# A change to a kernel

A Trainium2 kernel in raw Bass. Each change is traced through the code before it is run; then its result is given, and at the end why.

## The inputs

From the reference program:

~~~python
D_MODEL = 2048
BATCH = 1
SEQ = 256
DEPTH = 1
MIX_WIDTH = D_MODEL
DIFF_WIDTH = MIX_WIDTH // 2
MLA_WIDTH = MIX_WIDTH - DIFF_WIDTH
DIFF_HEAD_DIM = 64
DIFF_V_DIM = 2 * DIFF_HEAD_DIM
DIFF_HEADS = DIFF_WIDTH // DIFF_V_DIM
DIFF_ROT_DIM = DIFF_HEAD_DIM // 4
ROPE_THETA = 500000.0
LAMBDA_INIT_STD = 0.1
MLA_V_DIM = 128
MLA_HEADS = MLA_WIDTH // MLA_V_DIM
MLA_NOPE_DIM = 128
MLA_ROPE_DIM = 64
MLA_ROPE_THETA = 10000.0
Q_LORA_RANK = D_MODEL // 4
KV_LORA_RANK = D_MODEL // 8
D_FF = 4 * D_MODEL
Q_BLOCK = 128
NORM_EPS = 1e-6
N_MOD = 6
DIFF_Q_COLS = DIFF_HEADS * 2 * DIFF_HEAD_DIM
DIFF_K_COLS = DIFF_HEADS * 2 * DIFF_HEAD_DIM
DIFF_V_COLS = DIFF_HEADS * DIFF_V_DIM
IN_COLS = DIFF_Q_COLS + DIFF_K_COLS + DIFF_V_COLS + Q_LORA_RANK + KV_LORA_RANK + MLA_ROPE_DIM
HEAD_DIM = 64
A_Q_HEADS = 12
A_KV_HEADS = 4
A_GROUP = A_Q_HEADS // A_KV_HEADS
WINDOW = 128
BLOCK = 128
B_HEADS = 12
C_HEADS = 4
C_HEAD_DIM = 128
MEM_TOKENS = 256
N_BRANCHES = 3
EPS = 1e-6
def setup_inputs(seed=0):
    out = dict(first_inputs(seed))
    for name, value in second_inputs(seed + 1).items():
        if name != "x":
            out[name + "_2"] = value
    return out
def setup_inputs(seed=0):
    import zlib
    import numpy as np
    out = dict(_drawn_inputs(seed))
    spreads = {}
    factors = {'g_norm_mix': 8.0,
     'lambda_q1': 46.634,
     'lambda_k1': 64.0,
     'lambda_q2': 8.0,
     'lambda_k2': 8.0,
     'g_diff_sub': 7.286,
     'g_q_a': 8.0,
     'g_kv_a': 8.0,
     'g_norm_ffn': 3.498,
     'g_final': 2.795,
     'norm_gain_2': 7.348,
     'mem_norm_gain_2': 8.0,
     'q_gain_a_2': 8.0,
     'k_gain_a_2': 8.0,
     'sinks_a_2': 64.0,
     'q_gain_b_2': 8.0,
     'k_gain_b_2': 8.0,
     'q_gain_c_2': 8.0,
     'k_gain_c_2': 8.0}
    for name, (base, spread) in spreads.items():
        noise = np.random.default_rng([zlib.crc32(name.encode()), seed]).standard_normal(out[name].shape)
        drawn = base * np.exp(spread * noise) if base else spread * noise
        out[name] = __import__('jax').numpy.asarray(drawn.astype(out[name].dtype))
    for name, factor in factors.items():
        out[name] = (out[name] * factor).astype(out[name].dtype)
    return out
~~~

## The kernel

This version passes the check below. Parts that the changes do not touch are left out, as marked.

~~~python
from collections import deque
from contextlib import ExitStack
import numpy as np
import concourse.bass as bass
from concourse import mybir
F32 = mybir.dt.float32
F32R = mybir.dt.float32r
I32 = mybir.dt.int32
ALU = mybir.AluOpType
ACT = mybir.ActivationFunctionType
AX = mybir.AxisListType.X
P = 128
D = 2048
EPS = 1e-6
LAM0 = 0.8 - 0.6 * float(np.exp(-0.0))
NRAW, NSPLIT = 4, 3
# ... lines 17 to 24 left out
class Queue:
    def __init__(self, sem):
        self.sem, self.n, self.items = sem, 0, []
    def put(self, fn, *waits, mark=True):
        flat = []
        for w in waits:
            flat += w if isinstance(w, list) else [w]
        self.items.append((flat, fn, self.sem if mark else None, 1))
        self.n += mark
        return (self.sem, self.n)
# ... lines 35 to 41 left out
    def tok(self):
        return (self.sem, self.n)
    def run(self, eng):
        seen = {}
        for waits, fn, sem, by in self.items:
            for s, v in waits:
                if v > seen.get(id(s), 0):
                    eng.wait_ge(s, v)
                    seen[id(s)] = v
            ins = fn(eng)
            if sem is not None:
                ins.then_inc(sem, by)
class Bank:
    def __init__(self, ap):
        self.ap, self.free, self.busy = ap, [], False
    def release(self, tokens):
        self.free, self.busy = tokens, False
class Lhs:
    def __init__(self, hi, lo, n):
        self.hi, self.lo, self.ready, self.free = hi, lo, [None] * (n // 2), []
# ... lines 62 to 64 left out
def build(nc, ctx, a, out):
    def sb(name, shape, dt=F32, scope=ctx):
        return scope.enter_context(nc.sbuf_tensor(name, shape, dt))
    def sem(name):
        return ctx.enter_context(nc.semaphore(name))
    PE, AC, DV, PO = (Queue(sem(f"s_{n}")) for n in ("pe", "act", "dve", "pool"))
    SP = Queue(None)
    xf_dram = nc.dram_tensor("xf_scratch", (2 * P, D), F32, kind="Internal").ap()
    lhsA = Lhs(sb("lhsA_hi", [P, 16, 256], F32R), sb("lhsA_lo", [P, 16, 256], F32R), 16)
# ... lines 74 to 84 left out
    mkT = sb("mkT", [P, 4, 256])
# ... lines 86 to 95 stand in the diff
    used = [0]
# ... lines 97 to 100 left out
    turn = {}
# ... lines 102 to 126 stand in the diff
    raw_sem = [[sem(f"s_raw{i}"), 0] for i in range(NRAW)]
    raw_free = [[] for _ in range(NRAW)]
    state = dict(load=0, split=0, nsplit=0, unit=0)
    landed, halves, read = {}, {}, {}
    def load_to(i):
        while state["load"] < min(i, len(plan)):
# ... lines 133 to 135 left out
            landed[j] = SP.dma(dst, src.rearrange("(k p) n -> p k n", p=P), raw_sem[j % NRAW], raw_free[j % NRAW])
            state["load"] += 1
    def consume():
        j = state["split"]
        kind, _, n, what = plan[j]
        load_to(j + NRAW)
        src = raw[:, j % NRAW, 0:2 * n]
        if kind == "w":
            s = state["nsplit"]
            hi, lo = whi[:, s % NSPLIT, 0:2 * n], wlo[:, s % NSPLIT, 0:2 * n]
            free = read[s - NSPLIT] if s >= NSPLIT else []
            t_hi = AC.put(lambda e: e.activation(hi, src, ACT.Copy), landed[j], free)
            t_lo = DV.put(lambda e: e.tensor_tensor(lo, src, hi.bitcast(F32), ALU.subtract), landed[j], t_hi, free)
            halves[j] = (s, t_lo)
            raw_free[j % NRAW] = [t_lo]
            state["nsplit"] += 1
        else:
            raw_free[j % NRAW] = [ada_part(src, landed[j], *what)]
        state["split"] += 1
        if sums_due and j >= sums_due[0][0]:
            ada_reduce(*sums_due.popleft()[1])
        load_to(j + 1 + NRAW)
    def consume_to(i):
        while state["split"] < min(i, len(plan)):
            consume()
    def ahead_of(j):
        i = j + 1
        while i < len(plan) and plan[i][0] == "a":
# ... lines 164 to 181 stand in the diff
            pair = i + u["k_off"] // 2
            while lhs.ready[pair] is None:
                pump(1, 3)
            for kk in range(2):
                k = 2 * i + kk
                ka = k + u["k_off"]
# ... lines 188 to 202 left out
        lhs.free = [tok]
# ... lines 204 to 206 left out
    def rsqrt(ss, n, scale, dst, *waits):
        v, y, t = (x[:, 0:n] for x in nwt)
        k = DV.put(lambda e: e.tensor_scalar(v, ss, scale, EPS, ALU.mult, ALU.add), *waits)
# ... lines 210 to 217 left out
    def split_from(bank, n_k, scales, lhs, k0, tok, extra=()):
# ... lines 219 to 230 left out
    def turn_rows(bank, blocks, *waits):
        for i, src in enumerate(blocks):
            o = bank.ap[:, i * P:i * P + P]
            tok = PE.put(lambda e, o=o, s=src: e.transpose(o, s, ident), *waits, bank.free, mark=i == len(blocks) - 1)
        return tok
    def evac2(par, tok, n, dst, *waits, scale=None):
        s0 = 1.0 if scale is None else scale[0]
        t0 = AC.put(lambda e: e.activation(dst[:, 0, :], G[2 * par][:, 0:n], ACT.Copy, scale=s0), tok, *waits)
        if scale is None:
            t1 = DV.put(lambda e: e.tensor_copy(dst[:, 1, :], G[2 * par + 1][:, 0:n]), tok, *waits)
        else:
            t1 = DV.put(lambda e: e.tensor_scalar(dst[:, 1, :], G[2 * par + 1][:, 0:n], scale[1], None, ALU.mult),
                        tok, *waits)
        gfree[par] = [t0, t1]
        return [t0, t1]
    lhs_mem = Lhs(None, None, 16)
    lhs_q, lhs_kv, lhs_f, lhs_yz, lhs_y = (Lhs(None, None, n) for n in (4, 2, 16, 16, 16))
    def mix(us, adas, first=0):
        built = []
        total = sum((k[1] if isinstance(k, tuple) else k) // 2 for *_, k, _ in us)
        at = done = 0
        for w, c0, n, K, lhs in us:
            k_off, K = K if isinstance(K, tuple) else (0, K)
            u = dict(n=n, K=K, lhs=lhs, tiles=[], k_off=k_off)
            for k0 in range(0, K, 2):
                u["tiles"].append(len(plan))
                plan.append(("w", w[(k_off + k0) * P:(k_off + k0 + 2) * P, c0:c0 + n], n, None))
                at += 1
                while done < len(adas) and done * total < len(adas) * at:
                    ada(*adas[done])
                    done += 1
            built.append(u)
        return built
    def parts(cs):
        return [(c, k0) for c in cs for k0 in range(0, 16, 2)]
# ... lines 266 to 277 stand in the diff
                    parts([20, 21, 22, 23]) if g == 0 else [])
# ... lines 279 to 298 left out
    early = ExitStack()
    acc = [Bank(sb(f"acc{i}", [P, 2, 512], F32, early)) for i in range(2)]
    region = sb("region", [P, 11264], F32, early)
    start = ExitStack()
    accs, sums_due = deque(), deque()
    ada_done = {}
# ... lines 305 to 310 left out
        for kk in range(2):
# ... lines 312 to 325 left out
    def ada_token(c):
# ... lines 327 to 342 stand in the diff
                    tok = PE.put(lambda e, i=i, m=m: e.matmul(T.ap[:, m:m + 1], b.ap[:, i, P * m:P * m + P],
# ... lines 344 to 347 left out
            dst, bias = mods[:, c4:c4 + 4], vec[:, c4:c4 + 4]
# ... lines 349 to 354 left out
            else:
# ... lines 356 to 362 stand in the diff
        misc.append(c)
        return q.dma(dst, src, c, *waits)
# ... lines 365 to 382 left out
    T.free = [k]
# ... lines 384 to 393 left out
    k = DV.put(lambda e: e.tensor_tensor(vec[:, V_GG:V_GG + 16], vec[:, V_GG:V_GG + 16], vec[:, V_N2:V_N2 + 16],
# ... lines 395 to 402 stand in the diff
    t_m = load(AC, ms[:, :, :], a["mem_2"][0].rearrange("(t p) d -> p t d", p=P))
    posi = small[:, used[0]:used[0] + 2].bitcast(I32)
    used[0] += 2
# ... lines 406 to 412 stand in the diff
    sink = sm(12)
    t_sink = load(AC, sink, a["sinks_a_2"].to_broadcast([P, 12]))
# ... lines 415 to 421 stand in the diff
        k = DV.put(lambda e, t=t: e.tensor_scalar(ang[:, 40 * t:40 * t + 40], inv, posf[:, t:t + 1], None, ALU.mult),
# ... lines 423 to 446 left out
    ssx, ssm, rx, rm = sm(4), sm(4), sm(2), sm(2)
    consume_to(4)
    for src, ss, tl in ((ms, ssm, t_m), (xs, ssx, t_x)):
        for t in range(2):
            for q in range(2):
                kx = AC.put(lambda e, t=t, q=q, src=src, ss=ss: e.activation(
                    hn_sq.ap[:, :], src[:, t, 1024 * q:1024 * q + 1024], ACT.Square,
# ... lines 454 to 460 stand in the diff
# ... lines 461 to 467 left out
    t_rm = k
    for t in range(2):
# ... lines 470 to 476 stand in the diff
        sq = sq_.ap[:, 0:n * width].rearrange("p (n w) -> p n w", w=width)
# ... lines 478 to 490 left out
    hns = [Bank(sm(32)) for _ in range(2)]
# ... lines 492 to 498 stand in the diff
                                                    b.ap[:, :], ACT.Copy, scale=vec[:, V_KGC:V_KGC + 1]), k, t_vec)
# ... lines 500 to 503 left out
    par, tok = run(u_mem[0])
    r = take(rows)
# ... lines 506 to 512 stand in the diff
    def modulated(j, src, src_tok, sec, ready=None):
# ... lines 514 to 520 stand in the diff
        for i in range(2):
            kk = 2 * j + i
# ... lines 523 to 533 left out
        lhsA.ready[j] = tl
    for j in range(8):
        bg.append(modulated(j, [xs[:, t, (2 * j + i) * P:(2 * j + i + 1) * P] for i in range(2) for t in range(2)],
# ... lines 537 to 555 stand in the diff
            sin = trig[:, t, c0 + half:c0 + 2 * half].rearrange("p (a w) -> p a w", a=1).to_broadcast([P, segs, half])
# ... lines 557 to 564 left out
    def normed(r, ks, n, d0, extra=()):
# ... lines 566 to 573 left out
        for t in range(2):
# ... lines 575 to 580 stand in the diff
    def g_kvlat(r, ks):
        kr = rope(r.ap[:, :, 256:288].rearrange("p t (s w) -> p t s w", s=1),
                  r.ap[:, :, 288:320].rearrange("p t (s w) -> p t s w", s=1), 1, 32, 16, ks)
# ... lines 584 to 598 stand in the diff
            split_from(b, 2, [vec[:, c0 + i:c0 + i + 1] for i in range(2)], lhs, k0, tok, [lhsA.free, t_vec])
    def g_qk(r, ks, dst, h0, scale, name):
        v = r.ap[:, :, 0:512].rearrange("p t (s w) -> p t s w", w=64)
        k = rope(v[:, :, :, 0:8], v[:, :, :, 8:16], 8, 8, 0, ks)
# ... lines 603 to 640 stand in the diff
                    pb.ap[:, i, :], b.ap[:, 256 * t:256 * t + 256], ACT.Exp, bias=m.ap[:, i:i + 1],
# ... lines 642 to 647 left out
        for t in range(2):
            kt = DV.put(lambda e, t=t: e.tensor_scalar(pb.ap[:, 2 + t, :], pb.ap[:, 2 + t, :], s.ap[:, 2 + t:3 + t], None,
                                                       ALU.mult), k)
            kt = DV.put(lambda e, t=t: e.scalar_tensor_tensor(out=pb.ap[:, t, :], in0=pb.ap[:, t, :],
# ... lines 652 to 665 stand in the diff
                    O.ap[:, P * t:P * t + P], pt.ap[:, 256 * i + P * t:256 * i + P * t + P],
# ... lines 667 to 669 left out
        dst = oro[:, :, P * h:P * h + P]
        k = DV.put(lambda e: e.tensor_copy(dst, O.ap[:, 0:256].rearrange("p (t d) -> p t d", t=2)), tok, fence)
        for t in range(2):
# ... lines 673 to 681 stand in the diff
            b = rd[:, 8 * t:8 * t + 8].rearrange("p (h a) -> p h a", a=1).to_broadcast([P, 8, P])
# ... lines 683 to 695 stand in the diff
                                           start=True, stop=False), b.free, t_of["qn"], t_of["kn"], mark=False)
            tok = PE.put(lambda e, t=t: e.matmul(b.ap[:, 256 * t:256 * t + 256],
# ... lines 698 to 705 stand in the diff
        km = DV.put(lambda e: e.reduce_max(m.ap[:, 0:2], b.ap[:, :].rearrange("p (a b) -> p a b", a=2), AX),
                    tok, m.free)
        km = DV.put(lambda e: e.tensor_scalar(m.ap[:, 0:2], m.ap[:, 0:2], -scale, None, ALU.mult), km)
# ... lines 709 to 715 left out
# ... lines 716 to 734 stand in the diff
            o = dst[:, t, d0:d0 + dh]
# ... lines 736 to 742 left out
        O.release([k])
# ... lines 744 to 750 stand in the diff
        yield
        split_from(T, 2, [1.0, 1.0], lhsA, 8 + 2 * p, tok)
    def row_unit(u, **kw):
        par, tok = run(u, **kw)
        r = take(rows)
        return r, evac2(par, tok, u["n"], r.ap[:, :, 0:u["n"]], r.free)
    def sum_parts(u, c0, dst, *waits):
        par, tok = u
        gfree[par] = [DV.put(lambda e, t=t: e.tensor_tensor(dst[:, t, :], G[2 * par + t][:, :],
                                                            part[:, t, c0:c0 + 512], ALU.add),
                             tok, t_of["part", c0], *waits) for t in range(2)]
        return gfree[par]
    for i in range(6):
        par, tok = run(u_h0[i], width=3)
# ... lines 765 to 840 stand in the diff
        par, tok = run(u, **kw)
# ... lines 842 to 857 left out
        gfree[par] = fr
        x_tok[j] = toks
    def norm_rows(dst, *waits):
        k = DV.put(lambda e: e.reduce_sum(dst, ssr.rearrange("p (t j) -> p t j", j=4), AX), *waits)
        return rsqrt(dst, 2, 1.0 / D, dst, k)
    for j in range(4):
        add_in(u_out[j], j, gt, True, lambda j=j: ada_token(8 + j))
    drain()
    k = norm_rows(rr1, [t_of["ssr", j] for j in range(4)])
    lhsA.ready = [None] * 8
# ... lines 868 to 870 left out
        kr = [AC.put(lambda e: e.activation(r.ap[:, 0, :], xc[0], ACT.Copy, scale=rr1[:, 0:1]), k_rr, r.free, x_tok[jc]),
              DV.put(lambda e: e.tensor_scalar(r.ap[:, 1, :], xc[1], rr1[:, 1:2], None, ALU.mult), k_rr, r.free,
                     x_tok[jc])]
# ... lines 874 to 878 left out
    for c in range(12, 20):
# ... lines 880 to 891 stand in the diff
# ... lines 892 to 899 left out
# ... lines 900 to 906 stand in the diff
# ... lines 907 to 919 left out
        lhs_f.ready = [None] * 8
# ... lines 921 to 935 left out
    rfin, r2, r2h, rx2 = sm(2), sm(2), sm(2), sm(2)
    drain()
# ... lines 938 to 947 left out
# ... lines 948 to 953 stand in the diff
    mid = ExitStack()
# ... lines 955 to 968 left out
        par, tok = run(u)
# ... lines 970 to 979 left out
        gfree[par] = fr
        t_of["z"] = k
    def unit2(name):
        u = u_2[name]
        par, tok = run(u)
        r = take(rows)
        return r, evac2(par, tok, u["n"], r.ap[:, :, 0:u["n"]], r.free, t_r2, scale=r2s)
# ... lines 987 to 998 stand in the diff
# ... lines 999 to 1023 left out
    def g_c(r, ks, h0, off, also=()):
# ... lines 1025 to 1030 left out
    def forget(r, ks):
# ... lines 1032 to 1034 left out
        kk = DV.put(lambda e: e.tensor_scalar(fe, fl, -1.0, None, ALU.mult), k)
        kk = DV.put(lambda e: e.tensor_tensor(fe, fe, fl, ALU.max), kk)
        kk = AC.put(lambda e: e.activation(fe, fe, ACT.Exp, scale=-1.0), kk)
        kk = AC.put(lambda e: e.activation(fe, fe, ACT.Ln, bias=1.0), kk)
        return k, kk
    def g_f(k, kk):
# ... lines 1041 to 1047 stand in the diff
        yield
# ... lines 1049 to 1055 stand in the diff
        maps = [(0, 128), (128, 256)]
# ... lines 1057 to 1099 left out
        ks = ke
# ... lines 1101 to 1104 left out
        else:
# ... lines 1106 to 1119 stand in the diff
                O.ap[:, 64 * n:64 * n + 64], pt.ap[:, c0:c0 + P], vals[:, i, v0:v0 + 64], start=i == 0,
# ... lines 1121 to 1129 left out
# ... lines 1130 to 1145 stand in the diff
        yield
# ... lines 1147 to 1150 left out
        r, ks = unit2(f"a{i}")
        bg.append(g_a(r, ks, i))
    par, tok = run(u_2["va"])
    t_va = evac2(par, tok, 256, va, t_r2, fence, scale=r2s)
    drain(width=1)
# ... lines 1156 to 1159 left out
    r, ks = unit2("fc")
    drain()
# ... lines 1162 to 1166 left out
    r, ks = unit2("c1")
    bg.append(g_c(r, ks, 2, 0))
    for i in range(2):
        for n, dst, col, nm in (("q", qbT, V_QGB, "qbT"), ("k", kbT, V_KGB, "kbT")):
            r, ks = unit2(f"{n}b{i}")
            bg.append(g_b(r, ks, dst, 3 * i, col, nm))
        par, tok = run(u_2[f"vb{i}"])
        t_vb = evac2(par, tok, 384, vb[:, :, 384 * i:384 * i + 384], t_r2, fence, scale=r2s)
    drain()
# ... lines 1176 to 1179 left out
        par, tok = run(u)
        ks = [AC.put(lambda e, t=t: e.activation(b.ap[:, t, :], G[2 * par + t][:, :], ACT.Tanh, scale=r2h[:, t:t + 1]),
                     tok, b.free, t_r2) for t in range(2)]
        gfree[par] = ks
        b.tok = ks
# ... lines 1185 to 1189 left out
    drain()
    for p in range(3, 8):
        bg.append(turn_z(2 * p))
    drain()
    fence = [PE.tok(), AC.tok(), DV.tok(), PO.tok()]
# ... lines 1195 to 1198 left out
    xo = [Bank(sb(f"xo{i}", [P, 2, 512], F32, late)) for i in range(2)]
# ... lines 1200 to 1206 stand in the diff
            yield
# ... lines 1208 to 1210 left out
        b.tok = PO.dma(b.ap[:, :, :], xf_dram.rearrange("(t p) d -> p t d", p=P)[:, :, 512 * j:512 * j + 512],
                       xcnts[j % 2], b.free, fence)
# ... lines 1213 to 1244 left out
    drain()
    ocnt = [sem("s_out"), 0]
    for j in range(4):
        par, tok = run(u_o2[j])
# ... lines 1249 to 1252 left out
        b.free = [SP.dma(out[0].rearrange("(t p) d -> p t d", p=P)[:, :, 512 * j:512 * j + 512], b.ap[:, :, :], ocnt,
                         [k])]
# ... lines 1255 to 1308 left out
~~~

## The check

Each version is built for the chip and then run in the instruction-level simulator with its race detector on. The run must end, and the outputs must be finite and agree with the reference within bounds. A version can fail by a data race, a semaphore race, a deadlock, NaN or inf, wrong values, a read of memory that it has not written, or a refusal by the build. The simulator fills memory that was never written with NaN and refuses most reads of bytes that still belong to an earlier tile. The race detector takes semaphore waits and drains, with what follows from them, as order. Queue order serves between TensorE's matmuls and transposes, except in the row-tile case below; on another engine it does not order a compute instruction's write after an earlier compute instruction's read, whatever the distance. It also counts as data races, when nothing orders them, two engines on one PSUM bank and 32-partition quadrant, reads included; two matmuls from different row tiles of one tiling mode into one bank and quadrant; and two Pool instructions in which different Q7 cores both read or both write the same 16 partitions, the cores being counted from each operand's start partition. A wait on an engine's compute instruction covers its earlier compute instructions. Most reads of SBUF or PSUM bytes last written under another tensor's name are refused, padding included.

## Change 1, to the kernel above

~~~diff
--- before.py
+++ after.py
@@ -86,10 +86,13 @@
     mv = sb("mv", [P, 2, 512])
     hn_sq = Bank(sb("hn_sq", [P, 1024]))
     trig = sb("trig", [P, 2, 80])
+    SQ = [hn_sq]
     rot = [sb(f"rot{i}", [P, 128]) for i in range(4)]
     G = [ctx.enter_context(nc.psum_tensor(f"g{i}", [P, 512], F32)) for i in range(4)]
     gfree = [[], []]
+    GB = [Bank(g) for g in G]
     S0, S1, T, O = (Bank(ctx.enter_context(nc.psum_tensor(n, [P, 512], F32))) for n in ("pS0", "pS1", "pT", "pO"))
+    SB, TB, OB, SOB = [S0, S1], [T], [O], [S0, S1, O]
     ident = cst[:, C_ID:C_ID + 128]
     ones = cst[:, C_ONE:C_ONE + 128]
     tri = cst[:, C_U:C_U + 256]
@@ -102,25 +105,42 @@
     def nxt(ring):
         turn[id(ring)] = turn.get(id(ring), -1) + 1
         return ring[turn[id(ring)] % len(ring)]
-    def grab(b):
-        if isinstance(b, list):
-            b = nxt(b)
+    def grab(ring):
+        while all(b.busy for b in ring):
+            yield
+        b = nxt(ring)
         while b.busy:
-            yield
+            b = nxt(ring)
         b.busy = True
         return b
+    def grab2(ring):
+        while sum(not b.busy for b in ring) < 2:
+            yield
+        b = yield from grab(ring)
+        c = yield from grab(ring)
+        return b, c
     def idle(ring):
         while True:
             b = nxt(ring)
             if not b.busy:
                 return b
-    def take(b):
-        if isinstance(b, list):
-            b = nxt(b)
+    def take(ring):
+        while all(b.busy for b in ring):
+            pump(1, 4)
+        b = nxt(ring)
         while b.busy:
-            pump(1, 4)
+            b = nxt(ring)
         b.busy = True
         return b
+    def lend():
+        for i, b in enumerate(GB):
+            b.free = list(gfree[i // 2])
+        SB.extend(GB[0:2])
+        TB.append(GB[2])
+        OB.append(GB[3])
+    def give_back():
+        for ring in (SB, TB, OB):
+            ring[:] = [b for b in ring if b not in GB]
     plan = []
     def ada(c, k0):
         plan.append(("a", a["w_ada"][0, k0 * P:(k0 + 2) * P, 512 * c:512 * c + 512], 512, (c, k0)))
@@ -164,18 +184,38 @@
             i += 1
         return i + 1
     bg = deque()
+    started, counts, t_of = set(), {}, {}
     def pump(n=1, width=2):
         for _ in range(n):
-            for g in list(bg)[:width]:
-                if next(g, "end") == "end":
-                    bg.remove(g)
-    def drain(upto=None, width=2):
-        while bg and (upto is None or upto in bg):
+            live = 0
+            for g in list(bg):
+                if live < width or g in started:
+                    started.add(g)
+                    live += 1
+                    if next(g, "end") == "end":
+                        bg.remove(g)
+    def spare():
+        if state["split"] < len(plan) and plan[state["split"]][0] == "a":
+            consume()
+    def drain(width=2):
+        while bg:
             pump(1, width)
+            spare()
+    def mark(name, tok):
+        counts[name] = counts.get(name, 0) + 1
+        t_of[name] = tok
+    def need(name, n):
+        while counts.get(name, 0) < n:
+            yield
     def run(u, steps=1, width=2):
         par = state["unit"] % 2
         state["unit"] += 1
         lhs, n, K = u["lhs"], u["n"], u["K"]
+        for b in GB[2 * par:2 * par + 2]:
+            while b.busy:
+                pump(1, 4)
+            gfree[par] = gfree[par] + b.free
+            b.free = []
         for i, j in enumerate(u["tiles"]):
             consume_to(ahead_of(j))
             s, t_lo = halves[j]
@@ -266,12 +306,15 @@
     w_mkv, w_in, w_out = a["w_mem_kv_2"][0], a["w_in"][0], a["w_out"][0]
     u_mem = mix([(w_mkv, 0, 512, 16, lhs_mem), (w_mkv, 512, 512, 16, lhs_mem)], parts([0, 4, 1, 5]))
     A_ = lhsA
-    u_h0 = mix([(w_in, 512 * i, 512, (0, 8), A_) for i in range(6)], parts([2, 6, 3, 7]))
-    u_in = mix([(w_in, 3072, 512, 16, A_), (w_in, 3584, 320, 16, A_)]
-               + [(w_in, 512 * i, 512, (8, 8), A_) for i in range(6)], parts([12, 16, 13, 17, 14]))
-    u_q = mix([(a["w_q_b"][0], 384 * i, 384, 4, lhs_q) for i in range(4)]
-              + [(a["w_kv_b"][0], 512 * i, 512, 2, lhs_kv) for i in range(4)], parts([18, 15, 19]))
-    u_out = mix([(w_out, 512 * i, 512, 16, A_) for i in range(4)], parts([8, 9, 10, 11]))
+    u_h0 = mix([(w_in, 512 * i, 512, (0, 8), A_) for i in range(5)], parts([2, 6, 3, 7]))
+    u_h0 += mix([(w_in, 2560, 512, (0, 8), A_)], parts([12])[:4])
+    u_in = mix([(w_in, 512 * i, 512, (8, 8), A_) for i in range(6)], parts([12, 16, 13])[4:])
+    u_in += mix([(w_in, 3072, 512, 16, A_), (w_in, 3584, 320, 16, A_)], parts([17]))
+    u_q = mix(sum([[(a["w_q_b"][0], 384 * i, 384, 4, lhs_q), (a["w_kv_b"][0], 512 * i, 512, 2, lhs_kv)]
+                   for i in range(4)], []), parts([14]))
+    for part_ in parts([8, 9, 10, 11]):
+        ada(*part_)
+    u_out = mix([(w_out, 512 * i, 512, 16, A_) for i in range(4)], parts([18, 15, 19]))
     u_f1, u_f2 = [], []
     for g in range(4):
         u_f1 += mix([(a["w_ff1"][0], 512 * (4 * g + i), 512, 16, A_) for i in range(4)],
@@ -327,16 +370,16 @@
         while c not in ada_done:
             ada_reduce(*sums_due.popleft()[1])
         return ada_done[c]
-    gate = {}
+    gate_bias = {}
     def ada_reduce(c, b):
-        take(T)
+        T = take(TB)
         if c // 4 in (2, 5):
             j = c % 4
             for i in range(2):
                 tok = PE.put(lambda e, i=i: e.matmul(T.ap[:, :], ones, b.ap[:, i, :], start=i == 0, stop=i == 1),
                              b.tok, T.free, t_cst)
-            dst = gate["ap"][:, 512 * j:512 * j + 512]
-            ada_done[c] = DV.put(lambda e: e.tensor_tensor(dst, T.ap[:, :], dst, ALU.add), tok, gate["bias"][c // 4])
+            dst = gt[:, 512 * j:512 * j + 512]
+            ada_done[c] = DV.put(lambda e: e.tensor_tensor(dst, T.ap[:, :], dst, ALU.add), tok, gate_bias[c // 4])
         else:
             for m in range(4):
                 for i in range(2):
@@ -356,7 +399,8 @@
                 ada_done[c] = t
         T.release([ada_done[c]])
         b.free = [tok]
-    vrow = region[:, 4096:4352]
+    vrow = region[:, 10240:10496]
+    gt = region[:, 0:2048]
     misc = []
     def load(q, dst, src, *waits):
         c = [sem(f"s_ld{len(misc)}"), 0]
@@ -395,8 +439,8 @@
                                          ALU.mult), k)
     t_vec = DV.put(lambda e: e.tensor_scalar(vec[:, V_QGC:V_QGC + 1], vec[:, V_QGC:V_QGC + 1], 128.0 ** -0.5, None,
                                              ALU.mult), k)
-    xs = region[:, 0:4096].rearrange("p (t d) -> p t d", t=2)
-    ms = region[:, 4864:8960].rearrange("p (t d) -> p t d", t=2)
+    xs = region[:, 6144:10240].rearrange("p (t d) -> p t d", t=2)
+    ms = region[:, 0:4096].rearrange("p (t d) -> p t d", t=2)
     lhs_mem.hi = sb("lhsM_hi", [P, 16, 256], F32R, start)
     lhs_mem.lo = sb("lhsM_lo", [P, 16, 256], F32R, start)
     t_x = load(AC, xs[:, :, :], a["x"][0].rearrange("(t p) d -> p t d", p=P))
@@ -406,7 +450,7 @@
     pcnt = [sem("s_pos"), 0]
     for t in range(2):
         t_pos = AC.dma(posi[:, t:t + 1], a["positions"][0, t * P:t * P + P].rearrange("(p a) -> p a", a=1), pcnt)
-    lamv = region[:, 4352:4608].rearrange("p (a b) -> p a b", a=4)
+    lamv = region[:, 10496:10752].rearrange("p (a b) -> p a b", a=4)
     lcnt = [sem("s_lam"), 0]
     for i, n in enumerate(("lambda_q1", "lambda_k1", "lambda_q2", "lambda_k2")):
         t_lam = AC.dma(lamv[:, i, :], a[n].to_broadcast([P, 64]), lcnt)
@@ -415,7 +459,7 @@
     bfor = sm(12)
     t_bfor = load(AC, bfor, a["b_forget_2"].to_broadcast([P, 12]))
     posf, ang = sm(2), sm(80)
-    red = [region[:, 4608:4688], region[:, 4688:4768]]
+    red = [region[:, 10752:10832], region[:, 10832:10912]]
     inv = cst[:, C_INV:C_INV + 40]
     k = DV.put(lambda e: e.tensor_copy(posf, posi), t_pos)
     for t in range(2):
@@ -454,7 +498,7 @@
                     accum_out=ss[:, 2 * t + q:2 * t + q + 1]), tl, [AC.tok()])
     hn_sq.free = [kx]
     def mem_turned(j):
-        b = yield from grab((S0, S1, O)[j % 3])
+        b = yield from grab(SOB)
         tok = turn_rows(b, [ms[:, t, (2 * j + i) * P:(2 * j + i + 1) * P] for i in range(2) for t in range(2)], t_m, t_cst)
         yield
         split_from(b, 2, [vec[:, V_MN + 2 * j + i:V_MN + 2 * j + i + 1] for i in range(2)], lhs_mem, 2 * j, tok,
@@ -470,7 +514,7 @@
         t_xs = PO.put(lambda e, t=t: e.tensor_scalar(xs[:, t, :], xs[:, t, :], rx[:, t:t + 1], None, ALU.mult), k)
     def heads_norm(r, segs, width, tok, off=0):
         st = yield from grab(hns)
-        sq_ = yield from grab(hn_sq)
+        sq_ = yield from grab(SQ)
         n = 2 * segs
         ss, rr = st.ap[:, 0:n], st.ap[:, 16:16 + n]
         v = r.ap[:, :, off:off + segs * width].rearrange("p t (s w) -> p t s w", w=width)
@@ -492,7 +536,7 @@
     def mem_keys(r, tok):
         yield from heads_norm(r, 4, 128, tok)
         for j in range(2):
-            b = yield from grab((S0, S1)[j])
+            b = yield from grab(SB)
             k = turn_rows(b, [r.ap[:, t, (2 * j + i) * P:(2 * j + i + 1) * P] for i in range(2) for t in range(2)], r.norm)
             yield
             k2 = AC.put(lambda e, b=b, j=j: e.activation(mkT[:, 2 * j:2 * j + 2, :].rearrange("p a b -> p (a b)"),
@@ -506,7 +550,7 @@
     ks = evac2(par, tok, 512, r.ap, t_rm, r.free, scale=(rm[:, 0:1], rm[:, 1:2]))
     bg.append(mem_keys(r, ks))
     par, tok = run(u_mem[1])
-    t_mv = evac2(par, tok, 512, mv, t_rm, scale=(rm[:, 0:1], rm[:, 1:2]))
+    t_of["mv"] = evac2(par, tok, 512, mv, t_rm, scale=(rm[:, 0:1], rm[:, 1:2]))
     consume_to(state["split"] + 1)
     for c in (0, 4, 1, 5):
         ada_token(c)
@@ -514,7 +558,7 @@
         cs = [4 * sec + (sec // 2) * 4 + j // 2, 4 * sec + (sec // 2) * 4 + 4 + j // 2]
         while any(c not in ada_done for c in cs):
             yield
-        b = yield from grab((S0, S1, O)[j % 3])
+        b = yield from grab(SOB)
         tok = turn_rows(b, src, src_tok)
         yield
         tm = yield from grab(tmps)
@@ -537,19 +581,20 @@
                             [t_xs], 0))
     fence = [PE.tok(), AC.tok(), DV.tok(), PO.tok()]
     start.close()
-    region2 = sb("region2", [P, 8192], F32, early)
-    part = region[:, 4864:11008].rearrange("p (t d) -> p t d", t=2)
+    att = ExitStack()
+    region2 = sb("region2", [P, 8192], F32, att)
+    part = region[:, 0:6144].rearrange("p (t d) -> p t d", t=2)
+    oro = region[:, 2048:6144].rearrange("p (t d) -> p t d", t=2)
+    vm = region[:, 6144:8192].rearrange("p (t d) -> p t d", t=2)
+    qnT = region[:, 8192:10240].rearrange("p (h q) -> p h q", h=8)
+    qrT = region[:, 10240:11264].rearrange("p (h q) -> p h q", h=4)
     qT, kT = (region2[:, 2048 * i:2048 * i + 2048].rearrange("p (h q) -> p h q", h=8) for i in range(2))
     dv = region2[:, 4096:6144].rearrange("p (t d) -> p t d", t=2)
-    krT = region2[:, 6144:6400]
-    lat = region2[:, 6400:7936].rearrange("p (t d) -> p t d", t=2)
-    qnT, knT = (region[:, 2048 * i:2048 * i + 2048].rearrange("p (h q) -> p h q", h=8) for i in range(2))
-    vm = region[:, 4096:6144].rearrange("p (t d) -> p t d", t=2)
-    oro = region[:, 6144:10240].rearrange("p (t d) -> p t d", t=2)
-    qrT = region[:, 10240:11264].rearrange("p (h q) -> p h q", h=4)
+    lat = region2[:, 6144:7680].rearrange("p (t d) -> p t d", t=2)
+    knT = region2[:, 6144:8192].rearrange("p (h q) -> p h q", h=8)
+    krT = hn_sq.ap[:, 0:256]
     lhs_q.hi, lhs_q.lo = lhsA.hi[:, 8:12, :], lhsA.lo[:, 8:12, :]
     lhs_kv.hi, lhs_kv.lo = lhsA.hi[:, 12:14, :], lhsA.lo[:, 12:14, :]
-    t_of = {}
     def rope(x1, x2, segs, half, c0, tok):
         for t in range(2):
             cos = trig[:, t, c0:c0 + half].rearrange("p (a w) -> p a w", a=1).to_broadcast([P, segs, half])
@@ -575,6 +620,7 @@
             k = DV.put(lambda e, t=t: e.tensor_scalar(lat[:, t, d0:d0 + n], r.ap[:, t, 0:n], rq[:, t:t + 1], None,
                                                       ALU.mult), k, fence)
         t_of["lat", d0] = k
+        mark("lat", k)
     def g_lat(r, ks):
         yield from normed(r, ks, 512, 0)
         r.release([t_of["lat", 0]])
@@ -584,15 +630,15 @@
         kr = PO.put(lambda e: e.tensor_copy(r.ap[:, :, 320:384], r.ap[:, :, 256:320]), kr)
         yield from normed(r, ks, 256, 512)
         yield
-        yield from grab(S1)
-        tok = turn_rows(S1, [r.ap[:, t, 256:384] for t in range(2)], kr)
-        yield
-        t_of["krT"] = AC.put(lambda e: e.activation(krT[:, :], S1.ap[:, 0:256], ACT.Copy), tok, fence)
-        S1.release([t_of["krT"]])
+        b = yield from grab(SB)
+        tok = turn_rows(b, [r.ap[:, t, 256:384] for t in range(2)], kr)
+        yield
+        mark("krT", AC.put(lambda e: e.activation(krT, b.ap[:, 0:256], ACT.Copy), tok, hn_sq.free))
+        b.release([t_of["krT"]])
         r.release([tok, t_of["lat", 512]])
     def latents_turned():
-        for p, b in enumerate((S0, S1, T)):
-            take(b)
+        for p in range(3):
+            b = take(SB)
             lhs, c0, k0 = (lhs_q, V_QA + 2 * p, 2 * p) if p < 2 else (lhs_kv, V_KVA, 0)
             tok = turn_rows(b, [lat[:, t, (2 * p + i) * P:(2 * p + i + 1) * P] for i in range(2) for t in range(2)],
                             t_of["lat", 0], t_of["lat", 512])
@@ -603,38 +649,37 @@
         yield
         yield
         for p in range(2):
-            b = yield from grab((S0, S1)[p])
+            b = yield from grab(SB)
             tok = turn_rows(b, [r.ap[:, t, (2 * p + i) * P:(2 * p + i + 1) * P] for i in range(2) for t in range(2)], k)
             yield
             o = dst[:, h0 + 2 * p:h0 + 2 * p + 2, :].rearrange("p a b -> p (a b)")
             kk = AC.put(lambda e, o=o, b=b: e.activation(o, b.ap[:, :], ACT.Copy, scale=scale), tok, fence)
             b.release([kk])
-            t_of[name] = kk
+            mark(name, kk)
         r.release([tok])
     mx = [sm(4) for _ in range(4)]
     sums = [sm(4) for _ in range(4)]
     mxb = [Bank(x) for x in mx]
     smb = [Bank(x) for x in sums]
     def diff_head(h):
-        yield from grab(S0)
-        yield from grab(S1)
+        yield from need("qT", 4)
+        yield from need("kT", 4)
+        yield from need("dv", 2)
+        bs = yield from grab2(SB)
         m = yield from grab(mxb)
         s = yield from grab(smb)
-        for c in range(2):
-            b = (S0, S1)[c]
+        for c, b in enumerate(bs):
             for t in range(2):
                 tok = PE.put(lambda e, c=c, t=t, b=b: e.matmul(
                     b.ap[:, 256 * t:256 * t + 256], qT[64 * c:64 * c + 64, h, t * P:t * P + P],
                     kT[64 * c:64 * c + 64, h, :], start=True, stop=True), b.free, t_of["qT"], t_of["kT"])
         yield
-        for c in range(2):
-            b = (S0, S1)[c]
-            km = DV.put(lambda e, c=c, b=b: e.reduce_max(m.ap[:, 2 * c:2 * c + 2],
-                                                         b.ap[:, :].rearrange("p (a b) -> p a b", a=2), AX), tok, m.free)
-        km = DV.put(lambda e: e.tensor_scalar(m.ap, m.ap, -1.0, None, ALU.mult), km)
         pb = yield from grab(probs)
-        for c in range(2):
-            b = (S0, S1)[c]
+        for c, b in enumerate(bs):
+            mc = m.ap[:, 2 * c:2 * c + 2]
+            km = DV.put(lambda e, mc=mc, b=b: e.reduce_max(mc, b.ap[:, :].rearrange("p (a b) -> p a b", a=2), AX),
+                        tok, m.free)
+            km = DV.put(lambda e, mc=mc: e.tensor_scalar(mc, mc, -1.0, None, ALU.mult), km)
             for t in range(2):
                 i = 2 * c + t
                 ke = AC.put(lambda e, i=i, b=b, t=t: e.activation(
@@ -652,14 +697,14 @@
                                                               scalar=s.ap[:, t:t + 1], in1=pb.ap[:, 2 + t, :],
                                                               op0=ALU.mult, op1=ALU.add), kt)
         s.release([kt])
-        yield from grab(T)
+        T = yield from grab(TB)
         tok = turn_rows(T, [pb.ap[:, t, P * i:P * i + P] for i in range(2) for t in range(2)], kt)
         pb.release([tok])
         pt = yield from grab(pts)
         yield
         k = AC.put(lambda e: e.activation(pt.ap[:, :], T.ap[:, :], ACT.Copy), tok, pt.free)
         T.release([k])
-        yield from grab(O)
+        O = yield from grab(OB)
         for t in range(2):
             for i in range(2):
                 tok = PE.put(lambda e, t=t, i=i: e.matmul(
@@ -673,9 +718,10 @@
             ka = AC.put(lambda e, t=t: e.activation(O.ap[:, 256 + P * t:384 + P * t], O.ap[:, P * t:P * t + P], ACT.Square,
                                                     accum_out=ssd[:, 8 * t + h:8 * t + h + 1]), tok, k)
         O.release([ka])
-        t_of["ssd"] = ka
+        mark("ssd", ka)
     ssd, rd = sm(16), sm(16)
     def diff_end():
+        yield from need("ssd", 8)
         k = rsqrt(ssd, 16, 1.0 / 128, rd, t_of["ssd"])
         v = oro[:, :, 0:1024].rearrange("p t (h d) -> p t h d", d=P)
         for t in range(2):
@@ -683,13 +729,15 @@
             k = DV.put(lambda e, t=t, b=b: e.tensor_tensor(v[:, t], v[:, t], b, ALU.mult), k)
             yield
         for p in range(4):
-            yield from grab(T)
+            T = yield from grab(TB)
             tok = turn_rows(T, [oro[:, t, (2 * p + i) * P:(2 * p + i + 1) * P] for i in range(2) for t in range(2)], k)
             yield
             split_from(T, 2, [vec[:, V_SUB:V_SUB + 1]] * 2, lhsA, 2 * p, tok)
             yield
     def mla_head(h):
-        b = yield from grab((S0, S1)[h % 2])
+        for name, n in (("qn", h // 2 + 1), ("kn", h // 2 + 1), ("krT", 1)):
+            yield from need(name, n)
+        b = yield from grab(SB)
         o = 64 * (h % 2)
         for t in range(2):
             PE.put(lambda e, t=t: e.matmul(b.ap[:, 256 * t:256 * t + 256], qnT[:, h, t * P:t * P + P], knT[:, h, :],
@@ -698,8 +746,8 @@
                                                  qrT[o:o + 64, h // 2, t * P:t * P + P], krT[o:o + 64, :],
                                                  start=False, stop=True), t_of["krT"])
         yield
-        yield from softmax_pv(b, tok, (192 ** -0.5), vm, P * h, P, t_of["vm"], oro, 1024 + P * h)
-    def softmax_pv(b, tok, scale, vals, v0, dh, v_tok, dst, d0, fold=None):
+        yield from softmax_pv(b, tok, (192 ** -0.5), vm, P * h, P, "vm", oro, 1024 + P * h)
+    def softmax_pv(b, tok, scale, vals, v0, dh, v_name, dst, d0, fold=None):
         m = yield from grab(mxb)
         s = yield from grab(smb)
         pb = yield from grab(probs)
@@ -716,19 +764,19 @@
         kr = DV.put(lambda e: e.reciprocal(s.ap[:, 0:2], s.ap[:, 0:2]), ke)
         if fold:
             kr = DV.put(lambda e: e.tensor_tensor(s.ap[:, 0:2], s.ap[:, 0:2], fold, ALU.mult), kr)
-        yield from grab(T)
+        T = yield from grab(TB)
         tok = turn_rows(T, [pb.ap[:, t, P * i:P * i + P] for i in range(2) for t in range(2)], ke)
         pb.release([tok])
         pt = yield from grab(pts)
         yield
         k = AC.put(lambda e: e.activation(pt.ap[:, :], T.ap[:, :], ACT.Copy), tok, pt.free)
         T.release([k])
-        yield from grab(O)
+        O = yield from grab(OB)
         for t in range(2):
             for i in range(2):
                 tok = PE.put(lambda e, t=t, i=i: e.matmul(
                     O.ap[:, dh * t:dh * t + dh], pt.ap[:, 256 * i + P * t:256 * i + P * t + P],
-                    vals[:, i, v0:v0 + dh], start=i == 0, stop=i == 1), k, O.free, v_tok)
+                    vals[:, i, v0:v0 + dh], start=i == 0, stop=i == 1), k, O.free, t_of[v_name])
         pt.release([tok])
         yield
         for t in range(2):
@@ -744,7 +792,9 @@
         s.release([k])
         t_of[id(dst), d0] = k
     def mla_end(p):
-        yield from grab(T)
+        while any((id(oro), 1024 + P * h) not in t_of for h in (2 * p, 2 * p + 1)):
+            yield
+        T = yield from grab(TB)
         w = [t_of[id(oro), 1024 + P * h] for h in (2 * p, 2 * p + 1)]
         tok = turn_rows(T, [oro[:, t, 1024 + (2 * p + i) * P:1024 + (2 * p + i + 1) * P] for i in range(2) for t in range(2)],
                         w)
@@ -765,76 +815,84 @@
         t_of["part", 512 * i] = evac2(par, tok, 512, part[:, :, 512 * i:512 * i + 512], fence)
     for c in (2, 6, 3, 7):
         ada_token(c)
-    r, ks = row_unit(u_in[0], width=3)
-    bg.append(g_lat(r, ks))
-    r, ks = row_unit(u_in[1])
-    bg.append(g_kvlat(r, ks))
     for i in range(4):
-        got = run(u_in[2 + i], width=2)
+        got = run(u_in[i])
         r = take(rows)
         ks = sum_parts(got, 512 * i, r.ap, r.free)
         bg.append(g_qk(r, ks, qT if i < 2 else kT, 4 * (i % 2), 0.125 if i < 2 else 1.0, "qT" if i < 2 else "kT"))
     for i in range(2):
-        t_of["dv"] = sum_parts(run(u_in[6 + i], width=2), 2048 + 512 * i, dv[:, :, 512 * i:512 * i + 512], fence)
-    drain(width=2)
+        mark("dv", sum_parts(run(u_in[4 + i]), 2048 + 512 * i, dv[:, :, 512 * i:512 * i + 512], fence))
     fence = [PE.tok(), AC.tok(), DV.tok(), PO.tok()]
+    gate_bias[2] = load(PO, gt[:, :], a["b_ada"][0:1, 2 * D:3 * D].to_broadcast([P, D]), fence)
+    for h in range(8):
+        bg.append(diff_head(h))
+    r, ks = row_unit(u_in[6], width=3)
+    bg.appendleft(g_lat(r, ks))
+    r, ks = row_unit(u_in[7], width=3)
+    bg.appendleft(g_kvlat(r, ks))
+    lhsA.ready = [None] * 8
+    while counts.get("lat", 0) < 2:
+        pump(1, 4)
+        spare()
     latents_turned()
     def g_q(r, ks, i):
         v = r.ap[:, :, 0:384].rearrange("p t (s w) -> p t s w", w=192)
         k = rope(v[:, :, :, 128:160], v[:, :, :, 160:192], 2, 32, 16, ks)
-        yield from grab(T)
+        T = yield from grab(TB)
         tok = turn_rows(T, [r.ap[:, t, 192 * j:192 * j + P] for j in range(2) for t in range(2)], ks)
         yield
-        t_of["qn"] = DV.put(lambda e: e.tensor_copy(qnT[:, 2 * i:2 * i + 2, :].rearrange("p a b -> p (a b)"), T.ap[:, :]),
+        kq = DV.put(lambda e: e.tensor_copy(qnT[:, 2 * i:2 * i + 2, :].rearrange("p a b -> p (a b)"), T.ap[:, :]),
                             tok, fence)
-        T.release([t_of["qn"]])
+        T.release([kq])
         kc = PO.put(lambda e: e.tensor_copy(r.ap[:, :, 384:448], r.ap[:, :, 128:192]), k)
         kc = PO.put(lambda e: e.tensor_copy(r.ap[:, :, 448:512], r.ap[:, :, 320:384]), k)
-        yield from grab(T)
-        tok = turn_rows(T, [r.ap[:, t, 384:512] for t in range(2)], kc)
-        yield
-        t_of["qn"] = DV.put(lambda e: e.tensor_copy(qrT[:, i, :], T.ap[:, 0:256]), tok, fence)
-        T.release([t_of["qn"]])
+        T2 = yield from grab(TB)
+        tok = turn_rows(T2, [r.ap[:, t, 384:512] for t in range(2)], kc)
+        yield
+        kq = DV.put(lambda e: e.tensor_copy(qrT[:, i, :], T2.ap[:, 0:256]), tok, fence)
+        T2.release([kq])
+        mark("qn", kq)
         r.release([tok])
     def g_kv(r, ks, i):
         for j in range(2):
             kv_ = PO.put(lambda e, j=j: e.tensor_copy(vm[:, :, 256 * i + P * j:256 * i + P * j + P],
                                                       r.ap[:, :, 256 * j + P:256 * j + 2 * P]), ks, fence)
-        t_of["vm"] = kv_
-        yield from grab(T)
+        T = yield from grab(TB)
         tok = turn_rows(T, [r.ap[:, t, 256 * j:256 * j + P] for j in range(2) for t in range(2)], ks)
         yield
-        t_of["kn"] = DV.put(lambda e: e.tensor_copy(knT[:, 2 * i:2 * i + 2, :].rearrange("p a b -> p (a b)"), T.ap[:, :]),
+        kn = DV.put(lambda e: e.tensor_copy(knT[:, 2 * i:2 * i + 2, :].rearrange("p a b -> p (a b)"), T.ap[:, :]),
                             tok, fence)
-        T.release([t_of["kn"]])
+        T.release([kn])
+        mark("kn", kn)
+        mark("vm", kv_)
         r.release([tok, kv_])
-    heads = deque(diff_head(h) for h in range(8))
-    for i in range(8):
-        r, ks = row_unit(u_q[i], steps=2, width=3)
-        bg.appendleft(g_q(r, ks, i) if i < 4 else g_kv(r, ks, i - 4))
-        bg.append(heads.popleft())
-    drain(width=3)
-    bg.append(diff_end())
-    for h in range(8):
-        bg.append(mla_head(h))
-        if h % 2:
-            drain(width=3)
-            bg.append(mla_end(h // 2))
-    drain(width=3)
+    for i in range(4):
+        r, ks = row_unit(u_q[2 * i], steps=2, width=4)
+        bg.appendleft(g_q(r, ks, i))
+        r, ks = row_unit(u_q[2 * i + 1], steps=2, width=4)
+        bg.appendleft(g_kv(r, ks, i))
+        bg.append(mla_head(2 * i))
+        bg.append(mla_head(2 * i + 1))
+        if i == 1:
+            bg.append(diff_end())
+    for p in range(4):
+        bg.append(mla_end(p))
+    lend()
+    while counts.get("vm", 0) < 4 or len(bg) > 4:
+        pump(1, 6)
+        spare()
+    consume_to(u_out[0]["tiles"][0])
+    give_back()
+    drain(width=4)
     fence = [PE.tok(), AC.tok(), DV.tok(), PO.tok()]
-    early.close()
+    att.close()
     ffs = ExitStack()
-    acc[:] = [Bank(sb(f"accf{i}", [P, 2, 512], F32, ffs)) for i in range(2)]
-    for b in acc:
-        b.free = fence
-    xr = sb("xr", [P, 2, D], F32, ffs)
-    gt = sb("gt", [P, D], F32, ffs)
-    gfin = sb("gfin", [P, D], F32, ffs)
     lhs_f.hi, lhs_f.lo = sb("lhsF_hi", [P, 16, 256], F32R, ffs), sb("lhsF_lo", [P, 16, 256], F32R, ffs)
+    xr = region[:, 2048:6144].rearrange("p (t d) -> p t d", t=2)
+    gfin = region[:, 6144:8192]
+    hn_sq.free = fence
     t_xr = load(PO, xr[:, :, :], a["x"][0].rearrange("(t p) d -> p t d", p=P), fence)
-    gate["ap"] = gt
-    gate["bias"] = {2: load(PO, gt[:, :], a["b_ada"][0:1, 2 * D:3 * D].to_broadcast([P, D]), fence)}
-    t_gfin = load(PO, gfin[:, :], a["g_final"].rearrange("(a d) -> a d", a=1).to_broadcast([P, D]), fence)
+    t_gfin = load(PO, gfin, a["g_final"].rearrange("(a d) -> a d", a=1).to_broadcast([P, D]), fence)
     ssr, rr1 = sm(8), sm(2)
     x_tok = [[t_xr] for _ in range(4)]
     def add_in(u, j, g, stats, g_tok, **kw):
@@ -880,12 +938,12 @@
         ada_token(c)
     for jc in range(4):
         bg.append(chunk(jc))
-    gate["bias"][5] = load(PO, gt[:, :], a["b_ada"][0:1, 5 * D:6 * D].to_broadcast([P, D]), [DV.tok()])
+    gate_bias[5] = load(PO, gt[:, :], a["b_ada"][0:1, 5 * D:6 * D].to_broadcast([P, D]), [DV.tok()])
     ssg = sm(8)
     def final_chunk(j):
         for p in range(2):
             k0 = 4 * j + 2 * p
-            b = yield from grab((S0, S1, O)[(2 * j + p) % 3])
+            b = yield from grab(SOB)
             tok = turn_rows(b, [xr[:, t, (k0 + i) * P:(k0 + i + 1) * P] for i in range(2) for t in range(2)], x_tok[j])
             yield
             split_from(b, 2, [vec[:, V_GG + k0 + i:V_GG + k0 + i + 1] for i in range(2)], lhsA, k0, tok)
@@ -900,7 +958,7 @@
         hn_sq.free = [t_of["ssg"]]
     def relu2(r, ks, i):
         for p in range(2):
-            b = yield from grab((S0, S1, O)[(2 * i + p) % 3])
+            b = yield from grab(SOB)
             tok = turn_rows(b, [r.ap[:, t, (2 * p + q) * P:(2 * p + q + 1) * P] for q in range(2) for t in range(2)], ks)
             yield
             tm = yield from grab(tmps)
@@ -948,6 +1006,7 @@
     t_xf = PO.dma(xf_dram.rearrange("(t p) d -> p t d", p=P), xr[:, :, :], xcnt, kf)
     fence = [PE.tok(), AC.tok(), DV.tok(), PO.tok(), t_xf]
     ffs.close()
+    early.close()
     late = ExitStack()
     yz_hi = sb("yz_hi", [P, 16, 256], F32R, late)
     yz_lo = sb("yz_lo", [P, 16, 256], F32R, late)
@@ -987,12 +1046,12 @@
     def turn_to(blocks, dsts, cols, names, *waits):
         for i in range(0, len(dsts), 2):
             nb = min(2, len(dsts) - i)
-            yield from grab(T)
+            T = yield from grab(TB)
             tok = turn_rows(T, [b for bl in blocks[i:i + nb] for b in bl], *waits)
             t_of["turned"] = tok
             yield
             for q in range(nb):
-                k = DV.put(lambda e, q=q, i=i: e.tensor_scalar(dsts[i + q], T.ap[:, 256 * q:256 * q + 256], cols[i + q],
+                k = DV.put(lambda e, q=q, i=i, T=T: e.tensor_scalar(dsts[i + q], T.ap[:, 256 * q:256 * q + 256], cols[i + q],
                                                                None, ALU.mult), tok, t_vec, fence)
                 t_of[names[i + q]] = k
             T.release([k])
@@ -1041,7 +1100,7 @@
         k = DV.put(lambda e: e.tensor_scalar(fl, fl, 0.0, None, ALU.min), k)
         k = DV.put(lambda e: e.tensor_tensor(fl, fl, fe, ALU.subtract), k, kk)
         t_of["nl"] = DV.put(lambda e: e.tensor_scalar(ncol, fl, -1.0, None, ALU.mult), k)
-        yield from grab(T)
+        T = yield from grab(TB)
         PE.put(lambda e: e.matmul(T.ap[:, 0:12], tri[:, 0:128], fl[:, 0:12], start=True, stop=True), k, T.free, mark=False)
         PE.put(lambda e: e.matmul(T.ap[:, 12:24], ones, fl[:, 0:12], start=True, stop=False), mark=False)
         tok = PE.put(lambda e: e.matmul(T.ap[:, 12:24], tri[:, 0:128], fl[:, 12:24], start=False, stop=True))
@@ -1049,7 +1108,7 @@
         t_of["cq"] = DV.put(lambda e: e.tensor_copy(cq, T.ap[:, 0:24]), tok)
         T.release([t_of["cq"]])
     def causal_head(h, qt, kt, kv, vals, v_tok, z0, kind):
-        b = yield from grab((S0, S1)[h % 2])
+        b = yield from grab(SB)
         m = yield from grab(mxb)
         s = yield from grab(smb)
         p0 = 64 * (h % 2)
@@ -1106,14 +1165,14 @@
             m.release([ke])
         kr = DV.put(lambda e: e.reciprocal(s.ap[:, 0:2], s.ap[:, 0:2]), ks)
         kr = DV.put(lambda e: e.tensor_tensor(s.ap[:, 0:2], s.ap[:, 0:2], r2h, ALU.mult), kr, t_r2)
-        yield from grab(T)
+        T = yield from grab(TB)
         tok = turn_rows(T, [sc[:, i * P:i * P + P] for i in range(3)], ke)
         pb.release([tok])
         pt = yield from grab(pts)
         yield
         k = AC.put(lambda e: e.activation(pt.ap[:, 0:384], T.ap[:, 0:384], ACT.Copy), tok, pt.free)
         T.release([k])
-        yield from grab(O)
+        O = yield from grab(OB)
         v0 = 64 * (h // 3 if kind == "a" else h)
         for n, i, c0 in ((0, 0, 0), (1, 0, 128), (1, 1, 256)):
             tok = PE.put(lambda e, n=n, i=i, c0=c0: e.matmul(
@@ -1130,16 +1189,16 @@
         s.release([k])
         t_of["zz", z0 + 64 * h] = k
     def mem_head(h):
-        b = yield from grab((S0, S1)[h % 2])
+        b = yield from grab(SB)
         for t in range(2):
             tok = PE.put(lambda e, t=t: e.matmul(b.ap[:, 256 * t:256 * t + 256], qcT[:, h, t * P:t * P + P], mkT[:, h, :],
                                                  start=True, stop=True), b.free, t_of["qcT"], ready_c["mkT"])
         yield
-        yield from softmax_pv(b, tok, 1.0, mv, P * h, P, t_mv, z, 1536 + P * h, fold=r2h)
+        yield from softmax_pv(b, tok, 1.0, mv, P * h, P, "mv", z, 1536 + P * h, fold=r2h)
         t_of["zz", 1536 + P * h] = t_of[id(z), 1536 + P * h]
     def turn_z(k0):
         w = [v for q, v in t_of.items() if isinstance(q, tuple) and q[0] == "zz" and P * k0 <= q[1] < P * k0 + 2 * P]
-        yield from grab(T)
+        T = yield from grab(TB)
         tok = turn_rows(T, [z[:, t, (k0 + i) * P:(k0 + i + 1) * P] for i in range(2) for t in range(2)], w)
         yield
         split_from(T, 2, [1.0, 1.0], yz, k0, tok, fence)
@@ -1200,7 +1259,7 @@
     xcnts = [[sem(f"s_xo{i}"), 0] for i in range(2)]
     def turn_y(y, ks, j):
         for p in range(2):
-            b = yield from grab((S0, S1)[p])
+            b = yield from grab(SB)
             tok = turn_rows(b, [y.ap[:, t, (2 * p + i) * P:(2 * p + i + 1) * P] for i in range(2) for t in range(2)], ks)
             yield
             split_from(b, 2, [0.5, 0.5], lhs_y, 4 * j + 2 * p, tok, fence)
~~~

### Trace

1. The hunks, in order.
 - Rings: `GB`, `SB`, `TB`, `OB`, `SOB` over the PSUM banks, and `SQ` over `hn_sq`. `grab`/`take` accept only rings; `grab2`, `lend`, `give_back` are new.
 - `pump` keeps stepping started generators. `spare`, `mark`, `need` are new. `run` folds `b.free` of the lent G banks into `gfree`.
 - The plan is reordered; 32 ada tiles (c = 8..11) stand between `u_q` and `u_out`.
 - `ada_reduce` takes from `TB`; `gt` is `region[:, 0:2048]`.
 - `vrow`, `lamv`, `red`, `xs`, `ms` move inside `region`.
 - `part`, `oro`, `vm`, `qnT` move in `region`; `knT` shares `region2` 6144:8192 with `lat`; `krT` sits in `hn_sq`.
 - `diff_head`, `mla_head`, `softmax_pv`, `mla_end`, `g_q`, `g_kv` use rings and counts, and the attention driver overlaps them.
 - `att` replaces part of `early`; `xr`, `gfin` lie in `region`; `acc` stays.
 - Later functions take `SB`, `TB`, `OB`, `SOB`.

2. Can `grab` spin for ever? `while all(b.busy ...)` leaves only when a member is free, and no yield lies before the search, so it terminates. `grab2` needs two free banks and takes both in one step, so two heads cannot each hold one.

3. Instruction lambdas run later, in `Queue.run`. Does a local `T` rebound in a function mislead one? `g_q` uses `T` and `T2` separately. `turn_to` rebinds in a loop, and its lambda gained `T=T`. `diff_end` rebinds, but passes `T` to `turn_rows`, which evaluates `o` at once, and to `split_from`, which has its own parameter. `diff_head` binds `b=b` and `mc=mc`. `ada_reduce`, `mla_head`, `softmax_pv` and `causal_head` bind once per call. This closes.

4. `region` is 11264 columns. Early: `ms` 0:4096, `xs` 6144:10240, `vrow` 10240:10496, `lamv` to 10752, `red` to 10912. `part` 0:6144 is written with the fence taken after the memory units, so `ms` is finished; `xs` is disjoint from it. Closed.

5. Are the `xs` reads over before `vm` (6144:8192) and `qnT` (8192:10240)? The old `drain` before the fence is gone. `run(u_in[0])` has `k_off` 8 and loops on `lhs.ready[pair]` for pairs 4..7; the `u_h0` units need pairs 0..3. So all eight `modulated` generators have emitted their transposes. The new fence's `PE.tok()` covers them.

6. `gt` 0:2048 and `oro` 2048:6144 overlie `part`. Its readers are the six `sum_parts` on DV, all emitted before `fence = [...]`. The `gt` load waits on that fence, and so does the `oro` copy (`tok, fence`). The generators look up `fence` when they run, and `diff_head` is added after the reassignment. Closed.

7. `knT` overlies `lat`, whose writers come after the fence. `g_kv` copies into `knT` after `tok`, the last transpose of its own `turn_rows`. That transpose follows, on the PE queue, the twelve `latents_turned` transposes, which alone read `lat`. A wait on an engine's compute instruction covers its earlier compute instructions. Both writers are DV, and those transposes waited on `t_of["lat", ...]`. Closed.

8. `krT` in `hn_sq.ap[:, 0:256]`: the write waits on `hn_sq.free`. The earlier user `mem_keys` goes through `SQ`. `normed` may use the scratch; its body is left out. `g_kvlat` calls `normed` before `krT`, and `g_lat` has been at the front through the sixteen-block `run(u_in[7])`. Until attention ends no printed line takes `SQ` again, and `hn_sq.free = fence` follows the final drain. Closed as far as printed.

9. Counts: each `g_qk` marks its name twice, two units each, so `qT` = 4 and `kT` = 4; `dv` = 2. `need("qn", h // 2 + 1)` counts completions, not indices. Could `g_q(1)` finish before `g_q(0)`? `g_q(0)` is at the front through `run(u_q[1])` and `run(u_q[2])` with `steps=2`. It needs T twice, and diff heads each hold T for one step while only one pair of score banks feeds them. So `g_q(0)` finishes well before `g_q(1)` is created. The size of `rows` and the pump lines are left out; a small doubt stays.

10. `vm` is marked right after `kn` with no yield between, so `t_of["vm"]` exists at PV for the needed block. `t_of["mv"]` is set before `mem_head`.

11. Python livelock: a blocked `mla_head` occupies width. `g_q` and `g_kv` enter by `appendleft`, ahead of it, and diff heads stand ahead of `diff_end`. `mla_end` waits before taking T. The chain probs, T, pts, O is taken in one order and the O holder always proceeds. No cycle.

12. `mla_end` writes `lhsA` 8..15, where `lhs_q` (8:12) and `lhs_kv` (12:14) live. It is added after `run(u_q[7])`, so its transposes follow every `u_q` matmul on PE, and the split waits on them. `diff_end` writes 0..7, disjoint from both; `u_in[7]` reads are earlier on PE.

13. Lending: `lend` copies `gfree` after the last evacuation, so G0..G3 wait on their readers. `give_back` shrinks the rings, `drain(width=4)` releases holders, and `run` adds `b.free` to `gfree`. In `diff_head`, DV reduces one bank while AC reads the other; within one bank the exp follows `km`. No collision appears.

14. The last `u_q` tile makes `ahead_of` skip 32 ada tiles and one weight tile. That weight split needs `read[s - NSPLIT]`, which belongs to an earlier completed tile. `gate_bias[2]` was set earlier, so c = 8..11 reduce into `gt` correctly. The list 12,16,13,17,14,18,15,19 is complete.

15. Space: `region` 44 KiB, `acc` 8 KiB and `region2` 32 KiB as before; then `lhsF` 32 KiB replaces `region2`. `xr` 2048:6144 and `gfin` 6144:8192 load on the post-drain fence. `early.close()` follows a fence with `t_xf`. No growth over the attention peak.

16. Weighing: no certain fault was found. The riskiest new access is `knT` over `lat`, closed by `tok` in `g_kv`; the residual risks are the count-based `need` and unprinted scratch waits under the wider interleaving. The forecast is a pass.

Verdict before the run: it passes the check (chance of passing: 75 in 100).

### Result

The version failed with a data race.

~~~text
RaceCondition: Single-core race (core 0)
READ(region) without proper synchronization with prior op WRITE(region) which is Pool instruction #136, but this READ is only synchronized with Pool instructions through #135.
Prior Instruction I-10068 :  PL TensorCopy wait:S[s_dve]>=701 out=[dt.float32@region_set+6912:[[11264, 128], [1024, 2], [1, 128]]] in=[dt.float32@row2_set+128:[[1024, 128], [512, 2], [1, 128]]]  update:S[s_pool]++1
Current Instruction I-12102 :  PE Matmult wait:S[s_dve]>=726 out=[dt.float32@pO_set:[[512, 128], [1, 128]]] in=[dt.float32@region_set+6912:[[11264, 128], [1, 128]], dt.float32@pt0_set:[[512, 128], [1, 128]]] start_tensor_calc=True stop_tensor_calc=False tile_size=(128, 128) tile_position=(0, 0)  update:S[s_pe]++1
~~~

## Trying a fix

The PE read at `region` column 6912 is `vm` (from 6144) plus 768: head 6's PV operand. The prior write, Pool #136, is the copy of `g_kv(3)` with j = 0, since 256 * 3 = 768. The read is ordered only through Pool #135, likely the second copy of `g_kv(2)`. Both generators emit their Pool copies before `grab(TB)`. `appendleft` puts the newer one in front, so it can take T and mark first; then `g_kv(2)` marks and overwrites `t_of["vm"]` with its older token. The new count `need("kn", h // 2 + 1)` likewise names no block: head 4 could start on block 3's mark. A repair needs a mark and token per block for `qn`, `kn` and `vm`. Forcing `g_kv` order would leave `qn` ambiguous.

~~~diff
--- before.py
+++ after.py
@@ -736,16 +736,17 @@
             yield
     def mla_head(h):
-        for name, n in (("qn", h // 2 + 1), ("kn", h // 2 + 1), ("krT", 1)):
-            yield from need(name, n)
+        for name in (("qn", h // 2), ("kn", h // 2), "krT"):
+            yield from need(name, 1)
         b = yield from grab(SB)
         o = 64 * (h % 2)
         for t in range(2):
             PE.put(lambda e, t=t: e.matmul(b.ap[:, 256 * t:256 * t + 256], qnT[:, h, t * P:t * P + P], knT[:, h, :],
-                                           start=True, stop=False), b.free, t_of["qn"], t_of["kn"], mark=False)
+                                           start=True, stop=False), b.free, t_of["qn", h // 2], t_of["kn", h // 2],
+                   mark=False)
             tok = PE.put(lambda e, t=t: e.matmul(b.ap[:, 256 * t:256 * t + 256],
                                                  qrT[o:o + 64, h // 2, t * P:t * P + P], krT[o:o + 64, :],
                                                  start=False, stop=True), t_of["krT"])
         yield
-        yield from softmax_pv(b, tok, (192 ** -0.5), vm, P * h, P, "vm", oro, 1024 + P * h)
+        yield from softmax_pv(b, tok, (192 ** -0.5), vm, P * h, P, ("vm", h // 2), oro, 1024 + P * h)
     def softmax_pv(b, tok, scale, vals, v0, dh, v_name, dst, d0, fold=None):
         m = yield from grab(mxb)
@@ -852,5 +853,5 @@
         kq = DV.put(lambda e: e.tensor_copy(qrT[:, i, :], T2.ap[:, 0:256]), tok, fence)
         T2.release([kq])
-        mark("qn", kq)
+        mark(("qn", i), kq)
         r.release([tok])
     def g_kv(r, ks, i):
@@ -864,5 +865,6 @@
                             tok, fence)
         T.release([kn])
-        mark("kn", kn)
+        mark(("kn", i), kn)
+        t_of["vm", i] = kv_
         mark("vm", kv_)
         r.release([tok, kv_])
~~~

Each head now waits in Python for its own block and on the chip for that block's tokens, so head 6 waits for the last Pool copy of `g_kv(3)`, which covers #136. `mark("vm", kv_)` stays for the driver's count of four. Space is unchanged. A head may stay blocked longer, but the `g_q` and `g_kv` generators stand in front of it and need nothing from it. A later fault that the first one hid, for instance in the lent banks or the reused `region`, is the main risk. Chance of passing: 77 in 100.

The patched version passed the check.

The run confirms that per-block marks and tokens order the PV read of `vm` after its own copies; it was not run on a chip. The patch cures the fault and keeps the interleaving and the lent banks. The new `kn` and `qn` keys were not tested apart from the `vm` one, so the run does not prove that they are needed. That Pool #135 is `g_kv(2)`'s second copy, which the try calls likely, is not shown: `g_q(3)` is created between `g_kv(2)` and `g_kv(3)` and issues two Pool copies of its own, and left-out lines may issue more. The cause does not rest on it. Head 6 starts only after four `kn` marks, so the token that it read came from a block other than the fourth that finished after it. The try also asks for more than this race needs: with `t_of["vm"] = kv_` straight after the copies, the last recorded token would be the latest on Pool and would cover #136.

## Why change 1 failed

The deciding rule, from the message, is that a PE read needs a wait covering the Pool write. Before the change, `t_of["vm"] = kv_` stood straight after the copies, and `drain(width=3)` finished the `g_kv` generators before any `mla_head` was added. A chip is exposed too: the Trainium skill's architecture page says that engines run in parallel and that unsynchronised access to one memory is a real hazard.

The trace in hindsight. Step 10 went wrong: "so `t_of["vm"]` exists at PV for the needed block". It checked that a token existed, not whose it was. With `kv_` issued before `grab(TB)` and marked after the yield, finishing order can reverse token order.

Step 9 asked the right question, whether a count identifies a unit, but only for `g_q`. Its claim that `g_q(0)` "is at the front" holds for `run(u_q[1])` but is false for `run(u_q[2])`, since `g_kv(0)` is put ahead of it between the two. Its claim that diff heads "each hold T for one step" is not sure either: `grab(pts)` can yield while T is held.

The DV tokens `kq` and `kn` are issued beside their marks, so the last mark is the latest on DV; `kv_` is not. The names `qn` and `kn` therefore lacked only proof of which block was done, which the keys of the patched version supply.

To carry over. When several generators share one token name and may finish out of order, compare where each token is issued with where it is recorded. A completion count with the last recorded token need not cover every unit's write; for the units already marked it does where the tokens are of compute instructions on one engine and each is issued beside its mark.
